# A change to a kernel

A Trainium2 kernel in Tile. Each change is traced through the code before it is run; then its result is given, and at the end why.

## The inputs

From the reference program:

~~~python
D_MODEL = 1024
BATCH = 1
SEQ = 512
DEPTH = 1
POOL_WINDOWS = (2, 4, 8, 16)
POOL_GROUPS = len(POOL_WINDOWS)
POOL_WIDTH = D_MODEL // 2
POOL_GW = POOL_WIDTH // POOL_GROUPS
N_HEADS = 16
HEAD_DIM = 64
N_KV_GROUPS = 2
HPG = N_HEADS // N_KV_GROUPS
NSA_WIDTH = N_HEADS * HEAD_DIM
KV_WIDTH = N_KV_GROUPS * HEAD_DIM
CMP_LEN = 32
CMP_STRIDE = 16
CMP_HIDDEN = 256
SEL_BLOCK = 64
N_SEL = 16
WINDOW = 512
Q_BLOCK = 64
SEL_BONUS = 1e4
NEG_INF = -1e30
ROPE_THETA = 10000.0
D_FF = 4 * D_MODEL
RMS_EPS = 1e-6
IN_SIZES = (POOL_WIDTH, NSA_WIDTH, KV_WIDTH, KV_WIDTH, KV_WIDTH, KV_WIDTH, KV_WIDTH, KV_WIDTH, 3 * N_HEADS, 2 * D_MODEL)
N_IN = sum(IN_SIZES)
IN_SPLITS = tuple(int(v) for v in np.cumsum(IN_SIZES)[:-1])
kernel_name = 'hybrid_pool_nsa_gated_trunk'
_drawn_inputs = setup_inputs
def setup_inputs(seed: int = 0) -> dict:
    key = jax.random.key(seed)
    ks = jax.random.split(key, 20)
    f32 = jnp.float32
    def nrm(k, shape, fan_in):
        return jax.random.normal(k, shape, f32) * (fan_in ** -0.5)
    return {
        'x': jax.random.normal(ks[0], (BATCH, SEQ, D_MODEL), f32),
        'norm_mix': 1.0 + 0.05 * jax.random.normal(ks[1], (DEPTH, D_MODEL), f32),
        'w_in': nrm(ks[2], (DEPTH, D_MODEL, N_IN), D_MODEL),
        'w_pool': nrm(ks[3], (DEPTH, POOL_GROUPS, POOL_GW, POOL_GW), POOL_GW),
        'pool_scale': 1.0 + 0.1 * jax.random.normal(ks[4], (DEPTH, POOL_WIDTH), f32),
        'pe_k': 0.1 * jax.random.normal(ks[5], (DEPTH, CMP_LEN, HEAD_DIM), f32),
        'pe_v': 0.1 * jax.random.normal(ks[6], (DEPTH, CMP_LEN, HEAD_DIM), f32),
        'w_ck1': nrm(ks[7], (DEPTH, CMP_LEN * HEAD_DIM, CMP_HIDDEN), CMP_LEN * HEAD_DIM),
        'w_ck2': nrm(ks[8], (DEPTH, CMP_HIDDEN, HEAD_DIM), CMP_HIDDEN),
        'w_cv1': nrm(ks[9], (DEPTH, CMP_LEN * HEAD_DIM, CMP_HIDDEN), CMP_LEN * HEAD_DIM),
        'w_cv2': nrm(ks[10], (DEPTH, CMP_HIDDEN, HEAD_DIM), CMP_HIDDEN),
        'w_proj_pool': nrm(ks[11], (DEPTH, POOL_WIDTH, D_MODEL), POOL_WIDTH),
        'w_proj_nsa': nrm(ks[12], (DEPTH, NSA_WIDTH, D_MODEL), NSA_WIDTH),
        'w_out': nrm(ks[13], (DEPTH, D_MODEL, D_MODEL), D_MODEL),
        'norm_mlp': 1.0 + 0.05 * jax.random.normal(ks[14], (DEPTH, D_MODEL), f32),
        'w_ff1': nrm(ks[15], (DEPTH, D_MODEL, D_FF), D_MODEL),
        'w_ff2': nrm(ks[16], (DEPTH, D_FF, D_MODEL), D_FF),
        'norm_final': 1.0 + 0.05 * jax.random.normal(ks[17], (D_MODEL,), f32),
    }
def setup_inputs(seed=0):
    import zlib
    import numpy as np
    out = dict(_drawn_inputs(seed))
    spreads = {}
    factors = {'pe_k': 8.0, 'pe_v': 3.605}
    for name, (base, spread) in spreads.items():
        noise = np.random.default_rng([zlib.crc32(name.encode()), seed]).standard_normal(out[name].shape)
        drawn = base * np.exp(spread * noise) if base else spread * noise
        out[name] = __import__('jax').numpy.asarray(drawn.astype(out[name].dtype))
    for name, factor in factors.items():
        out[name] = (out[name] * factor).astype(out[name].dtype)
    return out
~~~

## The kernel

This version passes the check below. Parts that the changes do not touch are left out, as marked.

~~~python
from collections import deque
from contextlib import ExitStack
import numpy as np
import concourse.bacc as bacc
import concourse.bass as bass
import concourse.tile as tile
from concourse import mybir
from concourse._compat import with_exitstack
from concourse.bass_utils import run_bass_kernel_spmd
from concourse.masks import make_identity
F32 = mybir.dt.float32
FR = mybir.dt.float32r
AF = mybir.ActivationFunctionType
ALU = mybir.AluOpType
AX = mybir.AxisListType
D = 1024
S = 512
DFF = 4096
NH = 16
NPAIR = NH // 2
DH = 64
NT = S // 128
BIG = 1e30
EPS = 1e-6
C_COS, C_SIN, C_MASK, C_COSC, C_SINC, C_RC, C_VAL, C_CM = 0, 512, 1024, 1536, 1568, 1600, 1616, 1620
N_CST = 1620 + 128
def shape_constants():
# ... lines 28 to 31 left out
    def tables(pos):
        ang = (inv[p % (DH // 2)][:, None] * pos.astype(np.float32)[None, :]).astype(np.float32)
        return np.cos(ang).astype(np.float32), (np.sin(ang).astype(np.float32) * sign)
# ... lines 35 to 38 left out
    c[:, C_COSC:C_COSC + 32], c[:, C_SINC:C_SINC + 32] = -cc / 8, -sc / 8
    c[:, C_RC:C_RC + 16] = 1.0 / np.arange(1, 17, dtype=np.float32)[None, :]
    tok = np.arange(NT)[None, :] * 128 + p[:, None]
    c[:, C_VAL:C_VAL + NT] = tok >= 31
# ... lines 43 to 47 left out
def trunk(ctx: ExitStack, tc: tile.TileContext, A, out):
    nc = tc.nc
    PE, ACT, DVE, POOL = nc.tensor, nc.scalar, nc.vector, nc.gpsimd
    PSUM = bass.MemoryType.PSUM
    def pool(name, **kw):
        return tc.tile_pool(name=name, bufs=1, reuse_waits="tile", **kw)
# ... lines 54 to 58 left out
    w_f1, w_f2 = A["w_ff1"][0], A["w_ff2"][0]
    cp = ctx.enter_context(pool("const"))
    wp = ctx.enter_context(pool("weights"))
    ctx.enter_context(tc.manual_schedule())
    ident = cp.tile([128, 128], F32, name="ident")
    eps_t = cp.tile([128, 1], F32, name="eps_t")
    R1 = cp.tile([128, 8, S], FR, name="R1")
    R2 = cp.tile([128, 8, S], FR, name="R2")
    MA = cp.tile([128, 8, S], F32, name="MA")
    GB = cp.tile([128, 8, S], F32, name="GB")
    GBf = GB.rearrange("p j t -> p (j t)")
    WL = []
    RAW = 4
    def add_w(key, ap):
        WL.append((key, ap))
    def cols(w, c0, n=128):
        return w[:, c0:c0 + n].rearrange("(k p) c -> p k c", p=128)
    def add_cols(key, w, c0):
        add_w(key, [(cols(w, c0), 0)])
    def add_rows(key, w, r0, c0):
        add_w(key, [(w[r0:r0 + 256, c0:c0 + 512].rearrange("(k p) c -> p k c", p=128), 0)])
    def add_key(k):
        i = int(k[-1]) if k[-1].isdigit() else None
        if k in IN_COLS:
            add_cols(k, w_in, IN_COLS[k])
# ... lines 84 to 86 left out
        elif k[0] == "V":
            k0, k1 = ((0, 3), (3, 6), (6, 8))[i]
            wv = w_in[k0 * 128:k1 * 128, :].rearrange("(k p) c -> p k c", p=128)
            add_w(k, [(wv[:, :, 1920:2048], 0), (wv[:, :, 2176:2352], 128)])
        elif k == "wpool":
            add_w(k, [(w_pool.rearrange("g c d -> c g d"), 0)])
        elif k[:2] == "pp":
            add_w(k, [(w_pp[:, 256 * i:256 * i + 256].rearrange("(k p) c -> p k c", p=128), 0)])
        else:
            c0 = {"u": 0, "q": 512, "ga": 2352, "gb": 3376}[k[:-1]]
            add_cols(k, w_in, c0 + 128 * i)
    IN_COLS = {"ck": 1536, "cv": 1664, "ks": 1792, "kw": 2048}
    P1 = ["ck", "ks", "u0", "wk0", "kw", "wk1", "u1", "wk2", "q0", "wk3", "cv", "u2", "wv0", "q1", "wv1", "u3", "wv2",
          "q2", "wv3", "V0", "V1", "V2", "wpool"] + [f"ga{j}" for j in range(8)] + [f"pp{j}" for j in range(4)]
    FILL2 = ["q3", "gb0", "q4", "gb1", "q5", "gb2", "q6", "gb3", "q7", "gb4", "gb5", "gb6", "gb7"]
    AFTER = 2
    for k in P1 + FILL2:
        add_key(k)
    for j in range(8):
        add_cols(f"pn{j}", w_pn, 128 * j)
    for h in range(2):
        for i in range(4):
            add_rows(f"wo{h}{i}", w_o, 256 * i, 512 * h)
# ... lines 110 to 118 left out
    def emit_load():
        i = st["load"]
        if i >= len(WL):
            return
        st["load"] += 1
        key, segs = WL[i]
        a = segs[0][0].shape[1]
        b = sum(s.shape[2] for s, _ in segs)
        assert a * b <= 1024
        t = wp.tile([128, 1024], F32, tag="raw", bufs=RAW, name=f"raw{i}")
        v = t[:, :a * b].rearrange("p (a b) -> p a b", a=a)
        for s, o in segs:
            nc.sync.dma_start(v[:, :, o:o + s.shape[2]], s)
        raws[i] = (t, a, b)
    part = {}
    def emit_prep_half():
        if "h" not in part:
            i = st["prep"]
            if i >= len(WL):
                return
            while st["load"] <= i:
                emit_load()
            if WL[i][0] in dest:
                h, l = dest[WL[i][0]][:2]
            else:
                h = wp.tile([128, 1024], FR, tag="wh", bufs=2, name=f"wh{i}")
                l = wp.tile([128, 1024], FR, tag="wl", bufs=2, name=f"wl{i}")
            part.update(h=h, l=l, half=0)
        i, h, l = st["prep"], part["h"], part["l"]
        t, a, b = raws[i]
        n = a * b
        cut = (a // 2) * b
        sl = slice(0, cut) if part["half"] == 0 else slice(cut, n)
        if sl.stop > sl.start:
            ACT.activation(h[:, sl], t[:, sl], AF.Copy)
            DVE.tensor_tensor(l[:, sl], t[:, sl], h[:, sl].bitcast(F32), op=ALU.subtract)
        if part["half"] == 0:
            part["half"] = 1
            return
        part.clear()
        st["prep"] += 1
        raws.pop(i)
        emit_load()
        hls[i] = (h[:, :n].rearrange("p (a b) -> p a b", a=a), l[:, :n].rearrange("p (a b) -> p a b", a=a))
    def ahead():
        i = st["prep"]
        if i >= len(WL) or i > st["use"] + 3:
            return
        place = dest.get(WL[i][0], (None, None, "ring"))[2]
        if any(dest.get(WL[j][0], (None, None, "ring"))[2] == place for j in range(st["use"], i)):
            return
        emit_prep_half()
    def use(key):
        i = st["use"]
        st["use"] += 1
        assert WL[i][0] == key, (WL[i][0], key)
        while st["prep"] <= i:
            emit_prep_half()
        return hls.pop(i)
    def mms(ps, prods, first=True, last=True):
        n = len(prods)
        for j, (a, b) in enumerate(prods):
            PE.matmul(ps, a, b, start=first and j == 0, stop=last and j == n - 1, skip_group_check=True)
    def split_products(aH, aL, bH, bL):
        return [(aH, bH), (aH, bL), (aL, bH)]
    def pieces(ps, prods, k=4):
        n = len(prods)
        step = (n + k - 1) // k
        for s in range(0, n, step):
            e = min(n, s + step)
            mms(ps, prods[s:e], first=s == 0, last=e == n)
            ahead()
            yield
    side = deque()
    def step_side():
        for _ in range(len(side)):
            g = side.popleft()
            try:
                next(g)
                side.append(g)
            except StopIteration:
                pass
    def drain_side():
        while side:
            step_side()
    def run(gen):
        for _ in gen:
            step_side()
    hT = (R1, R2)
    def fm_products(wH, wL, xT, sub=0, nk=8, tok=slice(0, S)):
        prods = []
        for k in range(nk):
            prods += split_products(wH[:, k, 128 * sub:128 * sub + 128], wL[:, k, 128 * sub:128 * sub + 128],
                                    xT[0][:, k, tok], xT[1][:, k, tok])
        return prods
    def fm_halves(keys, psp, posts, tag, xT):
        ws, ps = [], []
        for h in range(2):
            tok = slice(256 * h, 256 * h + 256)
            for i, k in enumerate(keys):
                if h == 0:
                    ws.append(use(k))
                    ps.append(psp.tile([128, S], F32, tag=tag[0], bufs=tag[1], name="psF"))
                prods = fm_products(ws[i][0], ws[i][1], xT, tok=tok)
                for j, (a, b) in enumerate(prods):
                    PE.matmul(ps[i][:, tok], a, b, start=h == 0 and j == 0, stop=h == 1 and j == len(prods) - 1,
                              skip_group_check=True)
                    if j % 12 == 11:
                        ahead()
                        step_side()
                if h == 1:
                    r = posts[i](ps[i])
                    if r is not None:
                        side.append(r)
                yield
    def fm(key, psp, post, xT=hT, sub=0, nk=8):
        wH, wL = use(key) if isinstance(key, str) else key
        ps = psp.tile([128, S], F32, tag="F", bufs=2, name="psF")
        yield from pieces(ps, fm_products(wH, wL, xT, sub, nk))
        r = post(ps)
        if r is not None:
            side.append(r)
    def bcast(v, n):
        return bass.AP(tensor=v.tensor, offset=v.offset, ap=[[0, 128], [1, n]])
    POOL.memset(eps_t, EPS)
    tick = cp.tile([128, 1], F32, name="tick")
    ACT.activation(tick, eps_t, AF.Sqrt)
    op = ctx.enter_context(pool("op"))
    oT = op.tile([128, 8, S], F32, name="oT")
    oTf = oT.rearrange("p j t -> p (j t)")
    at = ExitStack()
    ap = at.enter_context(pool("att"))
    cst = ap.tile([128, N_CST], F32, name="cst")
    KH = [ap.tile([128, 4, 2, 128], FR, name=f"KH{g}") for g in range(2)]
    KL = [ap.tile([128, 4, 2, 128], FR, name=f"KL{g}") for g in range(2)]
    VV = ap.tile([128, 4, 2, 2, 128], FR, name="VV")
    GT = ap.tile([128, NT, 48], F32, name="GT")
    KC = [ap.tile([128, 64], FR, name=f"KC{g}") for g in range(2)]
    VC = [[ap.tile([128, 128], FR, name=f"VC{g}{o}") for o in range(2)] for g in range(2)]
    PC = ap.tile([128, NT, 128], F32, name="PC")
    rows = oTf[0:36, 2080:2208]
    w2 = {kv: oTf[:, 2208 + 128 * i:2336 + 128 * i].rearrange("p (k c) -> p k c", k=2) for i, kv in enumerate("kv")}
    e1 = ExitStack()
    ps1 = e1.enter_context(pool("ps1", space=PSUM))
    c0 = ExitStack()
    p0 = c0.enter_context(pool("p0"))
    grow = p0.tile([1, D], F32, name="grow")
    ones = p0.tile([1, 128], F32, name="ones")
    gB = p0.tile([128, D], F32, name="gB0")
    xt = [p0.tile([128, D], F32, name=f"x{i}") for i in range(NT)]
    nc.sync.dma_start(xt[0], x_d[0:128, :])
    ACT.dma_start(xt[1], x_d[128:256, :])
    nc.sync.dma_start(grow, A["norm_mix"])
    emit_load()
    nc.sync.dma_start(xt[2], x_d[256:384, :])
    ACT.dma_start(xt[3], x_d[384:512, :])
    emit_load()
    nc.sync.dma_start(rows[0:16, :], A["pe_k"][0].rearrange("(j a) d -> j (a d)", a=2))
    nc.sync.dma_start(rows[16:32, :], A["pe_v"][0].rearrange("(j a) d -> j (a d)", a=2))
    nc.sync.dma_start(rows[32:36, :], A["pool_scale"][0].rearrange("(g c) -> g c", c=128))
    emit_load()
    emit_load()
    nc.sync.dma_start(cst, A["cst"])
    for kv in "kv":
        nc.sync.dma_start(w2[kv], A[f"w_c{kv}2"][0].rearrange("(k p) c -> p k c", p=128))
    make_identity(nc, ident)
    POOL.memset(ones, 1.0)
    psg = [ps1.tile([128, 512], F32, tag="M", bufs=2, name="psM") for _ in range(2)]
    for h in range(2):
        PE.matmul(psg[h], ones, grow[:, 512 * h:512 * h + 512], start=True, stop=True)
        ACT.activation(gB[:, 512 * h:512 * h + 512], psg[h], AF.Copy)
    rr = [p0.tile([128, 3], F32, name=f"r{i}") for i in range(NT)]
    trs = {}
    def sums0(i):
        junk = p0.tile([128, D], F32, tag="junk", bufs=1, name="junk")
        ACT.activation(junk, xt[i], AF.Square, accum_out=rr[i][:, 0:1])
        ACT.activation(rr[i][:, 1:2], rr[i][:, 0:1], AF.Sqrt, bias=eps_t, scale=1.0 / D)
        DVE.reciprocal(rr[i][:, 2:3], rr[i][:, 1:2])
        eng = DVE
        for h in range(2):
            c = slice(512 * h, 512 * h + 512)
            eng.scalar_tensor_tensor(xt[i][:, c], xt[i][:, c], rr[i][:, 2:3], gB[:, c], op0=ALU.mult, op1=ALU.mult)
    def turn0(i):
        trs[i] = []
        for a in range(2):
            pt = ps1.tile([128, 4, 128], F32, tag="V", bufs=4, name="psTr")
            for k in range(4):
                PE.transpose(pt[:, k, :], xt[i][:, 512 * a + 128 * k:512 * a + 128 * k + 128], ident)
            trs[i].append(pt)
    def evac0(i):
        sl = slice(128 * i, 128 * i + 128)
        for a in range(2):
            ks = slice(4 * a, 4 * a + 4)
            ACT.activation(hT[0][:, ks, sl], trs[i][a], AF.Copy)
            DVE.tensor_tensor(hT[1][:, ks, sl], trs[i][a], hT[0][:, ks, sl].bitcast(F32), op=ALU.subtract)
    sums0(0)
    sums0(1)
# ... lines 316 to 325 left out
    emit_prep_half()
    evac0(2)
    first_posts = []
    first = fm_halves(("ck", "ks"), ps1, (lambda ps: first_posts[0](ps), lambda ps: first_posts[1](ps)), ("F", 2), hT)
    next(first)
    turn0(3)
    evac0(3)
    c0.close()
    ACT.activation(tick, eps_t, AF.Sigmoid)
    cosT, sinT = cst[:, C_COS:C_COS + S], cst[:, C_SIN:C_SIN + S]
    cmask = cst[:, C_MASK:C_MASK + S]
    POOL.memset(PC, 0.0)
    for r in VC:
        for v in r:
            POOL.memset(v.bitcast(F32), 0.0)
    scored = {"pairs": 0, "rope": 0}
    def rope(ps, scale, done, after=0):
        scored["rope"] += 1
        xr = ap.tile([128, S], F32, tag="rx", bufs=1, name="rx")
        sw = ap.tile([128, S], F32, tag="rs", bufs=1, name="rs")
        ACT.activation(xr, ps, AF.Copy, scale=scale)
        for b in range(4):
            a = b ^ 1
            nc.sync.dma_start(sw[32 * b:32 * b + 32, :], xr[32 * a:32 * a + 32, :])
        yield
        hs = [slice(0, S // 2), slice(S // 2, S)]
        for c in hs:
            POOL.tensor_tensor(xr[:, c], xr[:, c], cosT[:, c], op=ALU.mult)
            yield
        for c in hs:
            POOL.tensor_tensor(sw[:, c], sw[:, c], sinT[:, c], op=ALU.mult)
            yield
        for c in hs:
            yield
            DVE.tensor_tensor(xr[:, c], xr[:, c], sw[:, c], op=ALU.add)
        while scored["pairs"] < after:
            yield
        for _ in done(xr):
            yield
        scored["rope"] -= 1
    def k_done(br):
        def done(k):
            for g in range(2):
                src = k[64 * g:64 * g + 64, :].rearrange("p (a b) -> p a b", a=4)
                for h in range(2):
                    ACT.activation(KH[g][64 * h:64 * h + 64, :, br, :], src, AF.Copy)
                yield
                for h in range(2):
                    DVE.tensor_tensor(KL[g][64 * h:64 * h + 64, :, br, :], src,
                                      KH[g][64 * g:64 * g + 64, :, br, :].bitcast(F32), op=ALU.subtract)
        return done
    Q = {}
    def q_done(p):
        def done(q):
            t = ap.tile([128, 2, S], FR, tag="Q", bufs=3, name="Q")
            DVE.tensor_copy(t[0:64, 0, :], q[0:64, :])
            DVE.tensor_copy(t[64:128, 1, :], q[64:128, :])
            yield
            DVE.tensor_tensor(t[64:128, 0, :], q[0:64, :], t[0:64, 0, :].bitcast(F32), op=ALU.subtract)
            yield
            DVE.tensor_tensor(t[0:64, 1, :], q[64:128, :], t[64:128, 1, :].bitcast(F32), op=ALU.subtract)
            Q[p] = t
        return done
    with ExitStack() as c1:
        p1 = c1.enter_context(pool("p1"))
        w2d = p1.tile([128, 2, 2, 128], F32, name="w2d")
        for h in range(2):
            POOL.tensor_scalar(w2d[:, :, 0, 64 * h:64 * h + 64], w2["k"], 1.0, 1.0, op0=ALU.mult, op1=ALU.mult)
            for e in range(2):
                POOL.tensor_scalar(w2d[:, :, 1, 64 * h + 32 * e:64 * h + 32 * e + 32],
                                   w2["k"][:, :, 32 - 32 * e:64 - 32 * e], 1.0, 1.0, op0=ALU.mult, op1=ALU.mult)
        pec = p1.tile([128, 36], F32, name="pec")
        wkt = [p1.tile([128, 1024], FR, name=f"wkt{e}") for e in range(2)]
        for k in P1:
            if k[:2] in ("wk", "wv"):
                dest[k] = wkt + ["wkt"]
        def cmp_first(kv):
            def post(ps):
                b0 = 0 if kv == "k" else 2048
                kc = GBf[:, b0:b0 + 1024].rearrange("p (g t) -> p g t", g=2)
                for g in range(2):
                    ACT.activation(kc[0:64, g, :], ps[64 * g:64 * g + 64, :], AF.Copy)
                    ACT.activation(kc[64:128, g, 0:S - 1], ps[64 * g:64 * g + 64, 1:S], AF.Copy)
                a = GBf[:, b0 + 1024:b0 + 2048].rearrange("p (j n) -> p j n", j=16)
                POOL.memset(a[:, :, 31:64:32], 0.0)
                o = 0 if kv == "k" else 16
                for g in range(2):
                    v = bass.AP(tensor=kc.tensor, offset=kc[:, g, :].offset,
                                ap=[list(kc.ap[0]), [2, 16], [16, 31]])
                    DVE.tensor_tensor(a[:, :, 32 * g:32 * g + 31], v,
                                      pec[:, o:o + 16, None].to_broadcast([128, 16, 31]), op=ALU.add)
                t = p1.tile([128, 16, 128], FR, tag="cA", bufs=1, name="cA")
                DVE.tensor_copy(t[:, :, 0:64], a)
                DVE.tensor_tensor(t[:, :, 64:128], a, t[:, :, 0:64].bitcast(F32), op=ALU.subtract)
                cA[kv] = t
            return post
        cA = {}
        cps = {}
        def cmp_mlp1(kv, i):
            if i == 0:
                cps[kv] = ps1.tile([128, 256], F32, tag="V", bufs=4, name="psC1")
            ps = cps[kv]
            wH, wL = use(f"w{kv}{i}")
            for k in range(4):
                for w in (wH, wL):
                    PE.matmul(ps, cA[kv][:, 4 * i + k, :], w[:, k, :], start=i == 0 and k == 0 and w is wH,
                              stop=i == 3 and k == 3 and w is wL, skip_group_check=True)
            ahead()
            yield
            ahead()
            if i == 3:
                side.append(cmp_rest(kv, ps))
        def cmp_rest(kv, ps):
            t = oTf[0:64, 1056:2080].rearrange("p (a n) -> p a n", a=4)
            z, b, c = t[:, 0], t[:, 1], t[:, 2]
            ACT.activation(b, ps[64:128, :], AF.Copy)
            DVE.tensor_tensor(z, ps[0:64, :], b, op=ALU.add)
            yield
            DVE.tensor_tensor(b, z, z, op=ALU.mult)
            DVE.tensor_scalar(b, b, 0.044715, 1.0, op0=ALU.mult, op1=ALU.add)
            DVE.tensor_tensor(b, b, z, op=ALU.mult)
            ACT.activation(c, b, AF.Tanh, scale=float(np.sqrt(2.0 / np.pi).astype(np.float32)))
            yield
            DVE.scalar_tensor_tensor(b, c, 1.0, z, op0=ALU.add, op1=ALU.mult)
            yield
            yield
            yield
            pt = ps1.tile([128, 2, 64], F32, tag="M", bufs=2, name="psM")
            for i in range(2):
                PE.transpose(pt[:, i, :], b[:, 128 * i:128 * i + 128], ident[0:64, 0:64])
            gt = p1.tile([128, 2, 64], F32, tag="cg", bufs=2, name="cg")
            ACT.activation(gt, pt, AF.Copy, scale=0.5)
            yield
            yield
            pm = ps1.tile([128, 2, 64], F32, tag="M", bufs=2, name="psM")
            if kv == "k":
                for e in range(2):
                    for i in range(2):
                        PE.matmul(pm[:, e, :], w2d[:, i, e, :], gt[:, i, :], start=i == 0, stop=i == 1,
                                  skip_group_check=True)
                yield
                kk = p1.tile([128, 2, 64], F32, name="kk")
                for e, o in ((0, C_COSC), (1, C_SINC)):
                    DVE.tensor_tensor(kk[:, e, :].rearrange("p (g n) -> p g n", g=2),
                                      pm[:, e, :].rearrange("p (g n) -> p g n", g=2),
                                      cst[:, None, o:o + 32].to_broadcast([128, 2, 32]), op=ALU.mult)
                DVE.tensor_tensor(kk[:, 0, :], kk[:, 0, :], kk[:, 1, :], op=ALU.add)
                for g in range(2):
                    DVE.tensor_copy(KC[g][:, 0:32], kk[:, 0, 32 * g:32 * g + 32])
                    DVE.tensor_tensor(KC[g][:, 32:64], kk[:, 0, 32 * g:32 * g + 32], KC[g][:, 0:32].bitcast(F32),
                                      op=ALU.subtract)
            else:
                for i in range(2):
                    PE.matmul(pm[0:64, 0, :], gt[:, i, :], w2["v"][:, i, :], start=i == 0, stop=i == 1,
                              skip_group_check=True)
                yield
                for g in range(2):
                    for o in range(2):
                        r = slice(32 * o, 32 * o + 32)
                        DVE.tensor_copy(VC[g][o][r, 0:64], pm[32 * g:32 * g + 32, 0, :])
                        DVE.tensor_tensor(VC[g][o][r, 64:128], pm[32 * g:32 * g + 32, 0, :],
                                          VC[g][o][r, 0:64].bitcast(F32), op=ALU.subtract)
        wpl = [p1.tile([128, 4, 128], FR, name=f"wpl{e}") for e in range(2)]
        dest["wpool"] = [w.rearrange("p g c -> p (g c)") for w in wpl] + ["wpool"]
        yd = [p1.tile([128, 4, S], FR, name=f"yd{e}") for e in range(2)]
        def pool_mix(g):
            def post(ps):
                w = 2 << g
                u = oTf[:, 528 * (g % 2):528 * (g % 2) + 528]
                DVE.memset(u[:, 0:16], 0.0)
                ACT.activation(u[:, 16:], ps, AF.Copy)
                yield
                cur = u
                sh = 1
                while sh < w:
                    nx = GBf[:, 2560 + 528 * (sh % 3 - 1):2560 + 528 * (sh % 3)]
                    eng = DVE if sh == 1 else POOL
                    eng.tensor_tensor(nx[:, sh:], cur[:, sh:], cur[:, 0:16 + S - sh], op=ALU.add)
                    eng.tensor_copy(nx[:, 0:sh], u[:, 0:sh])
                    cur = nx
                    sh *= 2
                    yield
                d = GBf[:, 2048:2560]
                DVE.scalar_tensor_tensor(d, cur[:, 16:], 1.0 / w, u[:, 16:], op0=ALU.mult, op1=ALU.subtract)
                DVE.tensor_tensor(d[:, 0:w], cur[:, 16:16 + w], cst[:, C_RC:C_RC + w], op=ALU.mult)
                DVE.tensor_tensor(d[:, 0:w], d[:, 0:w], u[:, 16:16 + w], op=ALU.subtract)
                DVE.tensor_copy(yd[0][:, g, :], d)
                DVE.tensor_tensor(yd[1][:, g, :], d, yd[0][:, g, :].bitcast(F32), op=ALU.subtract)
            return post
        def project_v():
            psv = [ps1.tile([128, 304], F32, tag="V", bufs=4, name=f"psV{i}") for i in range(NT)]
            for i in range(3):
                wH, wL = use(f"V{i}")
                nk = wH.shape[1]
                for t in range(NT):
                    sl = slice(128 * t, 128 * t + 128)
                    prods = []
                    for k in range(nk):
                        prods += split_products(hT[0][:, 3 * i + k, sl], hT[1][:, 3 * i + k, sl], wH[:, k, :],
                                                wL[:, k, :])
                    mms(psv[t], prods, first=i == 0, last=i == 2)
                    ahead()
                    yield
            for t in range(NT):
                pv = psv[t][:, 0:256].rearrange("p (b g d) -> p b g d", b=2, g=2)
                ACT.activation(VV[:, t, :, :, 0:64], pv, AF.Copy)
                DVE.tensor_tensor(VV[:, t, :, :, 64:128], pv, VV[:, t, :, :, 0:64].bitcast(F32), op=ALU.subtract)
                ACT.activation(GT[:, t, :], psv[t][:, 256:304], AF.Sigmoid)
        def pool_out(g):
            ps = ps1.tile([128, S], F32, tag="F", bufs=2, name="psF")
            mms(ps, split_products(wpl[0][:, g, :], wpl[1][:, g, :], yd[0][:, g, :], yd[1][:, g, :]))
            sc = pec[:, 32 + g:33 + g]
            ACT.activation(yd[0][:, g, :], ps, AF.Copy, scale=sc)
            DVE.scalar_tensor_tensor(yd[1][:, g, :], ps, sc, yd[0][:, g, :].bitcast(F32), op0=ALU.mult,
                                     op1=ALU.subtract)
        first_posts += [cmp_first("k"), lambda ps: rope(ps, -0.125, k_done(0))]
        next(first)
        pr = ps1.tile([128, 36], F32, tag="M", bufs=2, name="psM")
        PE.transpose(pr, rows, ident[0:36, 0:36])
        DVE.tensor_copy(pec, pr)
        for _ in first:
            pass
        for k in P1[2:]:
            i = int(k[-1]) if k[-1].isdigit() else None
            if k == "kw":
                run(fm(k, ps1, lambda ps: rope(ps, -0.125, k_done(1))))
            elif k == "cv":
                run(fm(k, ps1, cmp_first("v")))
            elif k[0] == "w" and k != "wpool":
                run(cmp_mlp1(k[1], i))
            elif k[0] == "u":
                run(fm(k, ps1, pool_mix(i)))
            elif k[0] == "q":
                run(fm(k, ps1, lambda ps, i=i: rope(ps, 1.0, q_done(i))))
            elif k == "V0":
                run(project_v())
            elif k == "wpool":
                use(k)
            elif k[:2] == "ga":
                def post(ps, j=i):
                    ACT.activation(MA[:, j, :], ps, AF.Sigmoid)
                run(fm(k, ps1, post))
                if i < 4:
                    pool_out(i)
            elif k[:2] == "pp":
                w = use(k)
                for e in range(2):
                    def post(ps, jj=2 * i + e):
                        DVE.tensor_tensor(MA[:, jj, :], ps, MA[:, jj, :], op=ALU.mult)
                    run(fm(w, ps1, post, xT=yd, sub=e, nk=4))
        drain_side()
    e1.close()
    with ExitStack() as c2:
        p2 = c2.enter_context(pool("p2"))
        ps2 = c2.enter_context(pool("ps2", space=PSUM))
        def fill2():
            for k in FILL2:
                i = int(k[-1])
                if k[0] == "q":
                    while scored["rope"]:
                        yield True
                    post = (lambda i: lambda ps: rope(ps, 1.0, q_done(i), i - 2))(i)
                else:
                    def post(ps, i=i):
                        ACT.activation(GB[:, i, :], ps, AF.Copy)
                yield from fm(k, ps2, post)
        filler = fill2()
        fdone = [0]
        def fill(n=1):
            for _ in range(n):
                if next(filler, True):
                    return False
                fdone[0] += 1
            return True
        PTc = {}
        def cmp_scores(p):
            g = p // 4
            ps = ps2.tile([128, NT, 2, 64], F32, tag="S", bufs=3, name="psC")
            for qb in range(NT):
                for h in range(2):
                    PE.matmul(ps[:, qb, h, :], Q[p][:, h, 128 * qb:128 * qb + 128], KC[g], start=True, stop=True,
                              skip_group_check=True)
            w = p2.tile([128, NT, 2, 64], F32, tag="cw", bufs=1, name="cw")
            s8 = p2.tile([128, 3, 8], F32, tag="c8", bufs=1, name="c8")
            ACT.activation(w, ps, AF.Copy)
            cm = cst[:, C_CM:C_CM + 128].rearrange("p (q n) -> p q n", q=NT)
            wl = w[:, :, :, 0:32]
            wf = w.rearrange("p q h n -> p (q h) n")[:, :, 0:32]
            yield
            POOL.tensor_tensor(wl, wl, w[:, :, :, 32:64], op=ALU.add)
            for h in range(2):
                POOL.tensor_tensor(w[:, :, h, 0:32], w[:, :, h, 0:32], cm, op=ALU.add)
            yield
            yield
            DVE.tensor_reduce(s8[:, 0, :], wf, axis=AX.X, op=ALU.min)
            yield
            POOL.tensor_tensor(wf, wf, s8[:, 0, :, None].to_broadcast([128, 8, 32]), op=ALU.subtract)
            yield
            ACT.activation(wl, wl, AF.Exp, scale=-1.0)
            yield
            DVE.tensor_reduce(s8[:, 1, :], wf, axis=AX.X, op=ALU.add)
            DVE.reciprocal(s8[:, 2, :], s8[:, 1, :])
            r = s8[:, 2, :].rearrange("p (q h) -> p q h", q=NT)
            DVE.tensor_tensor(r, r, GT[:, :, 6 * p:6 * p + 6:3], op=ALU.mult)
            DVE.tensor_tensor(r, r, cst[:, C_VAL:C_VAL + NT, None].to_broadcast([128, NT, 2]), op=ALU.mult)
            yield
            POOL.tensor_tensor(PC[:, :, 0:64].rearrange("p q (h n) -> p q h n", h=2), wl,
                               r[:, :, :, None].to_broadcast([128, NT, 2, 32]), op=ALU.mult)
            yield
            yield
            pt = ps2.tile([128, S], F32, tag="T", bufs=2, name="psT")
            for qb in range(NT):
                PE.transpose(pt[:, 128 * qb:128 * qb + 128], PC[:, qb, :], ident)
            t = p2.tile([128, 2, S], FR, tag="pc", bufs=1, name="pc")
            ACT.activation(t[:, 0, :], pt, AF.Copy)
            DVE.tensor_tensor(t[:, 1, :], pt, t[:, 0, :].bitcast(F32), op=ALU.subtract)
            PTc[p] = t
        slots = []
        for p in range(NPAIR):
            for qb in (0, 1):
                for h in range(2):
                    slots.append((p, 0, None, qb, h))
            for br in range(2):
                for qb in (2, 3):
                    for h in range(2):
                        slots.append((p, 1, br, qb, h))
        live = {}
        PT = {}
        O = {}
        def score_pe(i):
            p, half, br, qb, h = slots[i]
            g = p // 4
            nb = qb + 1
            ps = ps2.tile([128, S], F32, tag="S", bufs=3, name="psS")
            q = Q[p][:, h, 128 * qb:128 * qb + 128]
            for K, a in ((KH[g], True), (KL[g], False)):
                if half == 0:
                    rhs, n = K[:, 0:nb, :, :], 256 * nb
                else:
                    rhs, n = K[:, 0:nb, br, :], 128 * nb
                PE.matmul(ps[:, 0:n], q, rhs, start=a, stop=not a, skip_group_check=True)
            live[i] = ps
        def blocks(i):
            p, half, br, qb, h = slots[i]
            nb = qb + 1
            if half == 0:
                return [(b, 128 * nb * b, nb) for b in range(2)]
            return [(br, 0, nb)]
        def smax(i):
            p, half, br, qb, h = slots[i]
            ps = live[i]
            sm = p2.tile([128, 3, 2], F32, tag="sm", bufs=4, name="sm")
            P = p2.tile([128, S], F32, tag="P", bufs=5, name="P")
            for e, (b, o, nb) in enumerate(blocks(i)):
                n = 128 * nb
                if half == 0:
                    s = ps[:, 0:2 * n].rearrange("p (a b c) -> p a b c", b=2, c=128)[:, :, b, :]
                else:
                    s = ps[:, 0:n].rearrange("p (a c) -> p a c", c=128)
                m = cmask[:, S - n:].rearrange("p (a c) -> p a c", c=128)
                DVE.tensor_tensor_reduce(out=s, in0=s, in1=m, scale=1.0, scalar=3e38, op0=ALU.add, op1=ALU.min,
                                         accum_out=sm[:, 0, e:e + 1])
            live[i] = (ps, sm, P)
        def expo(i):
            p, half, br, qb, h = slots[i]
            ps, sm, P = live[i]
            for e, (b, o, nb) in enumerate(blocks(i)):
                n = 128 * nb
                if half == 0:
                    s = ps[:, 0:2 * n].rearrange("p (a b c) -> p a b c", b=2, c=128)[:, :, b, :]
                else:
                    s = ps[:, 0:n].rearrange("p (a c) -> p a c", c=128)
                ACT.activation(P[:, o:o + n].rearrange("p (a c) -> p a c", c=128), s, AF.Exp,
                               bias=sm[:, 0, e:e + 1], scale=-1.0, accum_out=sm[:, 1, e:e + 1])
        def weight(i):
            p, half, br, qb, h = slots[i]
            ps, sm, P = live[i]
            head = 2 * p + h
            bl = blocks(i)
            nb_ = len(bl)
            c = 3 * head + 1 + bl[0][0]
            DVE.reciprocal(sm[:, 2, 0:nb_], sm[:, 1, 0:nb_])
            DVE.tensor_tensor(sm[:, 2, 0:nb_], sm[:, 2, 0:nb_], GT[:, qb, c:c + nb_], op=ALU.mult)
            for e, (b, o, nb) in enumerate(bl):
                n = 128 * nb
                POOL.tensor_scalar(P[:, o:o + n], P[:, o:o + n], sm[:, 2, e:e + 1], 1.0, op0=ALU.mult, op1=ALU.mult)
        def pt_tile(i):
            p, half, br, qb, h = slots[i]
            key = (p, br, qb)
            if key not in PT:
                PT[key] = [p2.tile([128, 4, 2, 128], FR, tag=f"PT{e}", bufs=3, name="PT") for e in range(2)]
            return PT[key]
        def turn_pe(i):
            p, half, br, qb, h = slots[i]
            ps, sm, P = live[i]
            n = sum(b[2] for b in blocks(i))
            pt = ps2.tile([128, S], F32, tag="T", bufs=2, name="psT")
            for j in range(n):
                PE.transpose(pt[:, 128 * j:128 * j + 128], P[:, 128 * j:128 * j + 128], ident)
            live[i] = (pt, n)
        def turn_views(i):
            h = slots[i][4]
            pt, n = live[i]
            tH, tL = pt_tile(i)
            return pt[:, 0:128 * n].rearrange("p (a c) -> p a c", c=128), tH[:, 0:n, h, :], tL[:, 0:n, h, :]
        def turn_hi(i):
            src, dH, dL = turn_views(i)
            ACT.activation(dH, src, AF.Copy)
        def turn_lo(i):
            src, dH, dL = turn_views(i)
            DVE.tensor_tensor(dL, src, dH.bitcast(F32), op=ALU.subtract)
            live.pop(i)
        def pv(i):
            p, half, br, qb, h = slots[i]
            g = p // 4
            if (p, half) not in O:
                O[p, half] = [ps2.tile([128, 2, 2, 128], F32, tag="O", bufs=1, name="psO"), 2 if half == 0 else 4]
# ... lines 743 to 757 left out
        def o_evac(p, half):
            ps = O.pop((p, half))[0]
            t = p2.tile([64, 2, 2, 128], F32, tag="ot", bufs=1, name="ot")
            ACT.activation(t, ps[64:128], AF.Copy)
            for h in range(2):
                DVE.tensor_tensor(oT[64 * h:64 * h + 64, p, 256 * half:256 * half + 256].rearrange(
                    "p (q c) -> p q c", q=2), ps[0:64, :, h, :], t[:, :, h, :], op=ALU.add)
# ... lines 765 to 771 left out
        after = deque()
        LAG, PLAG = 4, 2
# ... lines 774 to 812 left out
    OT = (p3.tile([128, 8, S], FR, name="OH"), p3.tile([128, 8, S], FR, name="OL"))
# ... lines 814 to 816 left out
    X1 = [p3.tile([128, D], F32, name=f"x1_{t}") for t in range(NT)]
    gB = p3.tile([128, D], F32, name="gB1")
    sq = p3.tile([128, NT, 8], F32, name="sq")
# ... lines 820 to 822 left out
    def bank():
        return ps3.tile([128, S], F32, tag="B", bufs=8, name="psB")
    def fm3(key, post, xT):
        wH, wL = use(key)
        ps = bank()
        for _ in pieces(ps, fm_products(wH, wL, xT)):
            step_side()
        post(ps)
    def tm3(key, half, aT, post):
        ps = [bank() for _ in range(NT)]
        for i in range(4):
            wH, wL = use(f"{key}{half}{i}")
            for t in range(NT):
# ... lines 836 to 843 left out
                step_side()
    def tm3_resident(key, half, aT, post):
        ws = [use(f"{key}{half}{i}") for i in range(4)]
        for t in range(NT):
            ps = bank()
            sl = slice(128 * t, 128 * t + 128)
            prods = []
            for k in range(8):
                wH, wL = ws[k // 2]
                prods += split_products(aT[0][:, k, sl], aT[1][:, k, sl], wH[:, k % 2, :], wL[:, k % 2, :])
            for _ in pieces(ps, prods):
                step_side()
            post(t, ps)
    def keep(keys, tiles):
        for i, k in enumerate(keys):
            dest[k] = [t.rearrange("p k c -> p (k c)")[:, 1024 * i:1024 * i + 1024] for t in tiles] + [k]
    p4 = ctx.enter_context(pool("p4"))
    def add_x(t, h, ps):
        DVE.tensor_tensor(X1[t][:, 512 * h:512 * h + 512], ps, X1[t][:, 512 * h:512 * h + 512], op=ALU.add)
    def square_sum(t, h):
        junk = p4.tile([128, 512], F32, tag="junk", bufs=1, name="junk")
        ACT.activation(junk, X1[t][:, 512 * h:512 * h + 512], AF.Square, accum_out=sq[:, t, h:h + 1])
        if h == 0:
            DVE.tensor_scalar(sq[:, t, 2:3], sq[:, t, 0:1], 1.0 / D, EPS, op0=ALU.mult, op1=ALU.add)
    def normed(t, out_t):
        ACT.activation(sq[:, t, 3:4], sq[:, t, 1:2], AF.Sqrt, bias=sq[:, t, 2:3], scale=1.0 / D)
        DVE.reciprocal(sq[:, t, 4:5], sq[:, t, 3:4])
        for h in range(2):
            c = slice(512 * h, 512 * h + 512)
            DVE.scalar_tensor_tensor(out_t[:, c], X1[t][:, c], sq[:, t, 4:5], gB[:, c], op0=ALU.mult, op1=ALU.mult)
    with ExitStack() as c3:
        q3 = c3.enter_context(pool("q3"))
        mT = (q3.tile([128, 8, S], FR, name="mH"), q3.tile([128, 8, S], FR, name="mL"))
# ... lines 877 to 881 left out
            def post(ps, j=j):
                DVE.tensor_tensor(GB[:, j, :], ps, GB[:, j, :], op=ALU.mult)
                DVE.tensor_tensor(GB[:, j, :], GB[:, j, :], MA[:, j, :], op=ALU.add)
                ACT.activation(mT[0][:, j, :], GB[:, j, :], AF.Copy)
                DVE.tensor_tensor(mT[1][:, j, :], GB[:, j, :], mT[0][:, j, :].bitcast(F32), op=ALU.subtract)
            fm3(f"pn{j}", post, OT)
        def post0(t, ps):
            add_x(t, 0, ps)
            square_sum(t, 0)
        tm3("wo", 0, mT, post0)
        def to_fm(t):
            xs = q3.tile([128, D], F32, tag="xs", bufs=1, name="xs")
# ... lines 894 to 907 left out
        def post1(t, ps):
            PS1[t] = ps
            g = to_fm(t)
            next(g)
            side.append(g)
        tm3_resident("wo", 1, mT, post1)
    a4 = ctx.enter_context(pool("a4"))
    for c in range(4):
        aT = [a4.tile([128, 8, S], FR, tag=f"a{e}", bufs=1, name="aT") for e in range(2)]
        def act_post(j, aT):
            def post(ps):
                r = p4.tile([128, S], F32, tag="r", bufs=1, name="r")
                ACT.activation(r, ps, AF.Relu)
                ACT.activation(r, r, AF.Square)
                ACT.activation(aT[0][:, j, :], r, AF.Copy)
                DVE.tensor_tensor(aT[1][:, j, :], r, aT[0][:, j, :].bitcast(F32), op=ALU.subtract)
            return post
# ... lines 925 to 935 left out
            def post0(t, ps):
                add_x(t, 0, ps)
                square_sum(t, 0)
            def post1(t, ps):
                add_x(t, 1, ps)
                square_sum(t, 1)
                o = MA[:, 2 * t:2 * t + 2, :].rearrange("p j c -> p (j c)")
                normed(t, o)
                nc.sync.dma_start(out_d[128 * t:128 * t + 128, :], o)
# ... lines 945 to 947 left out
NAMES = ["x", "norm_mix", "w_in", "w_pool", "pool_scale", "pe_k", "pe_v", "w_ck1", "w_ck2", "w_cv1", "w_cv2",
         "w_proj_pool", "w_proj_nsa", "w_out", "norm_mlp", "w_ff1", "w_ff2", "norm_final"]
def kernel(**inputs):
    arrays = {n: np.ascontiguousarray(np.asarray(inputs[n])) for n in NAMES}
    arrays["cst"] = shape_constants()
    nc = bacc.Bacc("TRN2", target_bir_lowering=False, num_devices=1)
    A = {n: nc.dram_tensor(n, v.shape, mybir.dt.from_np(v.dtype), kind="ExternalInput").ap()
         for n, v in arrays.items()}
    out = nc.dram_tensor("out_0_dram", (1, S, D), F32, kind="ExternalOutput").ap()
    with tile.TileContext(nc) as tc:
        trunk(tc, A, out)
    nc.compile()
    r = run_bass_kernel_spmd(nc, [arrays], core_ids=[0])
    return r.results[0]["out_0_dram"]
~~~

## The check

Each version is built for the chip and then run in the instruction-level simulator with its race detector on. The run must end, and the outputs must be finite and agree with the reference within bounds. A version can fail by a data race, a semaphore race, a deadlock, NaN or inf, wrong values, a read of memory that it has not written, or a refusal by the build. The simulator fills memory that was never written with NaN and refuses most reads of bytes that still belong to an earlier tile. Tile gives a tile its slot at its first write; tiles of one tag take their slots in the order in which the code first writes them, while other ready work may be reordered; a deadlock over slots is found when the kernel is built.

## Change 1, to the kernel above

~~~diff
--- before.py
+++ after.py
@@ -96,8 +96,8 @@
             c0 = {"u": 0, "q": 512, "ga": 2352, "gb": 3376}[k[:-1]]
             add_cols(k, w_in, c0 + 128 * i)
     IN_COLS = {"ck": 1536, "cv": 1664, "ks": 1792, "kw": 2048}
-    P1 = ["ck", "ks", "u0", "wk0", "kw", "wk1", "u1", "wk2", "q0", "wk3", "cv", "u2", "wv0", "q1", "wv1", "u3", "wv2",
-          "q2", "wv3", "V0", "V1", "V2", "wpool"] + [f"ga{j}" for j in range(8)] + [f"pp{j}" for j in range(4)]
+    P1 = ("ck ks u0 wk0 u1 wk1 kw wk2 u2 wk3 cv u3 wv0 q0 wv1 V0 V1 V2 wv2 q1 wv3 wpool ga0 ga1 q2 "
+          "ga2 ga3 ga4 ga5 ga6 ga7 pp0 pp1 pp2 pp3").split()
     FILL2 = ["q3", "gb0", "q4", "gb1", "q5", "gb2", "q6", "gb3", "q7", "gb4", "gb5", "gb6", "gb7"]
     AFTER = 2
     for k in P1 + FILL2:
@@ -131,6 +131,7 @@
             nc.sync.dma_start(v[:, :, o:o + s.shape[2]], s)
         raws[i] = (t, a, b)
     part = {}
+    mode = {"pool": False}
     def emit_prep_half():
         if "h" not in part:
             i = st["prep"]
@@ -151,7 +152,8 @@
         sl = slice(0, cut) if part["half"] == 0 else slice(cut, n)
         if sl.stop > sl.start:
             ACT.activation(h[:, sl], t[:, sl], AF.Copy)
-            DVE.tensor_tensor(l[:, sl], t[:, sl], h[:, sl].bitcast(F32), op=ALU.subtract)
+            eng = POOL if part["half"] and mode["pool"] else DVE
+            eng.tensor_tensor(l[:, sl], t[:, sl], h[:, sl].bitcast(F32), op=ALU.subtract)
         if part["half"] == 0:
             part["half"] = 1
             return
@@ -266,9 +268,9 @@
     ones = p0.tile([1, 128], F32, name="ones")
     gB = p0.tile([128, D], F32, name="gB0")
     xt = [p0.tile([128, D], F32, name=f"x{i}") for i in range(NT)]
+    nc.sync.dma_start(grow, A["norm_mix"])
     nc.sync.dma_start(xt[0], x_d[0:128, :])
     ACT.dma_start(xt[1], x_d[128:256, :])
-    nc.sync.dma_start(grow, A["norm_mix"])
     emit_load()
     nc.sync.dma_start(xt[2], x_d[256:384, :])
     ACT.dma_start(xt[3], x_d[384:512, :])
@@ -286,7 +288,7 @@
     psg = [ps1.tile([128, 512], F32, tag="M", bufs=2, name="psM") for _ in range(2)]
     for h in range(2):
         PE.matmul(psg[h], ones, grow[:, 512 * h:512 * h + 512], start=True, stop=True)
-        ACT.activation(gB[:, 512 * h:512 * h + 512], psg[h], AF.Copy)
+        DVE.tensor_copy(gB[:, 512 * h:512 * h + 512], psg[h])
     rr = [p0.tile([128, 3], F32, name=f"r{i}") for i in range(NT)]
     trs = {}
     def sums0(i):
@@ -332,6 +334,7 @@
     evac0(3)
     c0.close()
     ACT.activation(tick, eps_t, AF.Sigmoid)
+    mode["pool"] = True
     cosT, sinT = cst[:, C_COS:C_COS + S], cst[:, C_SIN:C_SIN + S]
     cmask = cst[:, C_MASK:C_MASK + S]
     POOL.memset(PC, 0.0)
@@ -340,7 +343,8 @@
             POOL.memset(v.bitcast(F32), 0.0)
     scored = {"pairs": 0, "rope": 0}
     def rope(ps, scale, done, after=0):
-        scored["rope"] += 1
+        assert not scored["rope"]
+        scored["rope"] = 1
         xr = ap.tile([128, S], F32, tag="rx", bufs=1, name="rx")
         sw = ap.tile([128, S], F32, tag="rs", bufs=1, name="rs")
         ACT.activation(xr, ps, AF.Copy, scale=scale)
@@ -362,24 +366,25 @@
             yield
         for _ in done(xr):
             yield
-        scored["rope"] -= 1
+        scored["rope"] = 0
     def k_done(br):
         def done(k):
             for g in range(2):
-                src = k[64 * g:64 * g + 64, :].rearrange("p (a b) -> p a b", a=4)
+                r = [slice(64 * h, 64 * h + 64) for h in range(2)]
+                src = k[r[g], :].rearrange("p (a b) -> p a b", a=4)
                 for h in range(2):
-                    ACT.activation(KH[g][64 * h:64 * h + 64, :, br, :], src, AF.Copy)
+                    ACT.activation(KH[g][r[h], :, br, :], src, AF.Copy)
                 yield
-                for h in range(2):
-                    DVE.tensor_tensor(KL[g][64 * h:64 * h + 64, :, br, :], src,
-                                      KH[g][64 * g:64 * g + 64, :, br, :].bitcast(F32), op=ALU.subtract)
+                DVE.tensor_tensor(KL[g][r[g], :, br, :], src, KH[g][r[g], :, br, :].bitcast(F32), op=ALU.subtract)
+                yield
+                ACT.activation(KL[g][r[1 - g], :, br, :], KL[g][r[g], :, br, :].bitcast(F32), AF.Copy)
         return done
     Q = {}
     def q_done(p):
         def done(q):
             t = ap.tile([128, 2, S], FR, tag="Q", bufs=3, name="Q")
-            DVE.tensor_copy(t[0:64, 0, :], q[0:64, :])
-            DVE.tensor_copy(t[64:128, 1, :], q[64:128, :])
+            ACT.activation(t[0:64, 0, :], q[0:64, :], AF.Copy)
+            ACT.activation(t[64:128, 1, :], q[64:128, :], AF.Copy)
             yield
             DVE.tensor_tensor(t[64:128, 0, :], q[0:64, :], t[0:64, 0, :].bitcast(F32), op=ALU.subtract)
             yield
@@ -401,12 +406,11 @@
                 dest[k] = wkt + ["wkt"]
         def cmp_first(kv):
             def post(ps):
-                b0 = 0 if kv == "k" else 2048
-                kc = GBf[:, b0:b0 + 1024].rearrange("p (g t) -> p g t", g=2)
+                kc = GBf[:, 0:1024].rearrange("p (g t) -> p g t", g=2)
                 for g in range(2):
                     ACT.activation(kc[0:64, g, :], ps[64 * g:64 * g + 64, :], AF.Copy)
                     ACT.activation(kc[64:128, g, 0:S - 1], ps[64 * g:64 * g + 64, 1:S], AF.Copy)
-                a = GBf[:, b0 + 1024:b0 + 2048].rearrange("p (j n) -> p j n", j=16)
+                a = GBf[:, 1024:2048].rearrange("p (j n) -> p j n", j=16)
                 POOL.memset(a[:, :, 31:64:32], 0.0)
                 o = 0 if kv == "k" else 16
                 for g in range(2):
@@ -445,6 +449,7 @@
             DVE.tensor_scalar(b, b, 0.044715, 1.0, op0=ALU.mult, op1=ALU.add)
             DVE.tensor_tensor(b, b, z, op=ALU.mult)
             ACT.activation(c, b, AF.Tanh, scale=float(np.sqrt(2.0 / np.pi).astype(np.float32)))
+            yield
             yield
             DVE.scalar_tensor_tensor(b, c, 1.0, z, op0=ALU.add, op1=ALU.mult)
             yield
@@ -487,10 +492,15 @@
                                           VC[g][o][r, 0:64].bitcast(F32), op=ALU.subtract)
         wpl = [p1.tile([128, 4, 128], FR, name=f"wpl{e}") for e in range(2)]
         dest["wpool"] = [w.rearrange("p g c -> p (g c)") for w in wpl] + ["wpool"]
+        POOL.memset(GBf[:, 2560:2576], 0.0)
+        POOL.memset(GBf[:, 3088:3104], 0.0)
         yd = [p1.tile([128, 4, S], FR, name=f"yd{e}") for e in range(2)]
+        mixing = []
         def pool_mix(g):
             def post(ps):
                 w = 2 << g
+                assert not mixing
+                mixing.append(g)
                 u = oTf[:, 528 * (g % 2):528 * (g % 2) + 528]
                 DVE.memset(u[:, 0:16], 0.0)
                 ACT.activation(u[:, 16:], ps, AF.Copy)
@@ -499,18 +509,18 @@
                 sh = 1
                 while sh < w:
                     nx = GBf[:, 2560 + 528 * (sh % 3 - 1):2560 + 528 * (sh % 3)]
-                    eng = DVE if sh == 1 else POOL
-                    eng.tensor_tensor(nx[:, sh:], cur[:, sh:], cur[:, 0:16 + S - sh], op=ALU.add)
-                    eng.tensor_copy(nx[:, 0:sh], u[:, 0:sh])
+                    POOL.tensor_tensor(nx[:, sh:], cur[:, sh:], cur[:, 0:16 + S - sh], op=ALU.add)
                     cur = nx
                     sh *= 2
                     yield
                 d = GBf[:, 2048:2560]
                 DVE.scalar_tensor_tensor(d, cur[:, 16:], 1.0 / w, u[:, 16:], op0=ALU.mult, op1=ALU.subtract)
-                DVE.tensor_tensor(d[:, 0:w], cur[:, 16:16 + w], cst[:, C_RC:C_RC + w], op=ALU.mult)
-                DVE.tensor_tensor(d[:, 0:w], d[:, 0:w], u[:, 16:16 + w], op=ALU.subtract)
-                DVE.tensor_copy(yd[0][:, g, :], d)
-                DVE.tensor_tensor(yd[1][:, g, :], d, yd[0][:, g, :].bitcast(F32), op=ALU.subtract)
+                yield
+                POOL.tensor_tensor(d[:, 0:w], cur[:, 16:16 + w], cst[:, C_RC:C_RC + w], op=ALU.mult)
+                POOL.tensor_tensor(d[:, 0:w], d[:, 0:w], u[:, 16:16 + w], op=ALU.subtract)
+                ACT.activation(yd[0][:, g, :], d, AF.Copy)
+                POOL.tensor_tensor(yd[1][:, g, :], d, yd[0][:, g, :].bitcast(F32), op=ALU.subtract)
+                mixing.clear()
             return post
         def project_v():
             psv = [ps1.tile([128, 304], F32, tag="V", bufs=4, name=f"psV{i}") for i in range(NT)]
~~~

### Trace

1. The diff, hunk by hunk.
 - `P1` is reordered: `u1`, `kw`, `u3`, `q0`, `q1`, `q2` move, and `V0 V1 V2` now stand between `wv1` and `wv2`. This touches WL order and PSUM tags F, V, M.
 - `mode` and `emit_prep_half`: the second half of a low part goes to POOL.
 - `grow` is loaded first, and gB is evacuated by DVE.
 - `rope`: a flag with an assert. `k_done`: one subtract, then an ACT copy across partitions. `q_done`: ACT copies.
 - `cmp_first`: k and v share GBf[0:2048].
 - `cmp_rest`: one more yield.
 - `pool_mix`: zeroed prefixes at GBf 2560 and 3088, work moved to POOL and ACT, a `mixing` assert.

2. Weight order. `use` asserts `WL[i][0] == key`, and WL is built from P1. The consuming loop walks `P1[2:]`. At `V0` it calls `project_v`, which uses V0, V1, V2; the items "V1" and "V2" match no branch. Next comes wv2. The strings agree, so no assert fires here. `add_key` is partly left out, but its keys are unchanged.

3. Does the rope assert hold? `rope` is a generator, so the assert runs at its first next. Its own yields number 7 (one after the DMAs, two cos, two sin, two in the add loop). `k_done` now yields 4 times, so a k rope needs 12 nexts; a q rope needs 10.
 - rope(ks) is queued at the end of `first`. u0 gives 4 steps, wk0 1, u1 4, wk1 1, and kw 4: the 12th falls inside kw. rope(kw) is appended after kw's last step, so the flag is 0.
 - rope(kw) then gets wk2 1, u2 4, wk3 1, cv 4, u3 4: finished inside u3. q0 comes later.
 - rope(q0): wv1 1, then 12 from `project_v`: finished.
 - rope(q1): wv3 1, ga0 4, ga1 4, q2 4 = 13, against 10 needed. rope(q2) is appended after q2. The assert holds throughout phase 1, and `drain_side` empties the rest. In phase 2 `fill2` yields while the flag is set.

4. Does the mixing assert hold? `pool_mix(g)` needs g+4 nexts. g=0 needs 4: wk0 1 plus u1 4. g=1 needs 5: wk1 1 plus kw 4, exactly 5, before u2. g=2 needs 6: wk3 1, cv 4, u3's first. g=3 needs 7 and gets wv0, q0, wv1 and more. It never meets a busy list.

5. Prefix zeros. For sh=1 and 4, `nx` is GBf[2560:3088]; for sh=2 and 8 it is [3088:3616]. `nx[:, sh:]` is written and `nx[:, 0:sh]` is left alone. Are columns 0 to sh-1 zero? The memsets cover 16 columns each. Later writes to columns sh to 15 add zeros to zeros, since u[:, 0:16] is 0. Formerly cmp_first("v") wrote 2048 to 4095; now it stays below 2048, so the zeros survive. No unwritten byte is read.

6. `cmp_first` sharing. Largest index read in kc is 2*15 + 16*30 = 510; the upper half is written for 0 to 510. The v pass overwrites GBf after k's readers, and Tile tracks that tensor's accesses. cA has one slot; v's cA is written after wk3's matmuls in code order. Closed by the order `wk3 cv`.

7. Engine legality. The new POOL operands are raw, wh/wl, GBf, oTf, yd and cst, all SBUF; the Trainium skill's PSUM page bars GpSimd from PSUM, and none of these is there. DVE reads one PSUM operand for gB. The KL copy reads partitions r[g] just written and writes the other half, in the same tile, as tracked accesses.

8. PSUM tag V, `bufs=4`. Writers: the eight psTr tiles (finished), psC1 for k, psC1 for v, then psV0 to psV3. Tags F 2, M 2 and V 4 use all 8 banks. When are these tiles live in the new order?
 - psC1(k) is first written at wk0; its last read is in `cmp_rest`, queued after wk3, which has a few steps to drain before V0: cv 4, u3 4, wv0 1 and more. The reads of ps are in its first next, so this slot is free.
 - psC1(v) is created in `if i == 0: cps[kv] = ps1.tile(... tag="V", bufs=4 ...)` at wv0. Accumulation continues at wv1, wv2 and wv3, with `stop=i == 3 and k == 3`. Its readers run in `cmp_rest`, appended only after wv3.
 - In the old order V0 stood after wv3. In the new one `project_v` runs between wv1 and wv2, so psC1(v) is held throughout.

9. Following `project_v` with that slot held. At i=0: t=0 writes psV0, second of four slots; t=1 writes psV1, third; t=2 writes psV2, fourth; t=3 must first-write psV3 and finds none. Which holder can release?
 - psV0, psV1 and psV2 are released after their evacuation, and that loop (`for t in range(NT): pv = ...`) is traced after all 12 groups; psV0 still needs its i=1 and i=2 matmuls.
 - psC1(v) needs wv2 and wv3, traced after psV3's matmuls.
 All of those matmuls sit on PE behind psV3's first matmul. In the written order PE cannot pass it.

10. Could reordering let wv2 and wv3 go first? The context enters `tc.manual_schedule()`, whose name points to the written order. Even the V chain cannot supply a slot: psV0 needs V2's weights, whose wh slot (bufs=2, after V0 and V1) waits for V0's readers, psV3's matmul among them. Only hoisting wv2, wv3 and `cmp_rest` ahead of the blocked work would escape, with their prep, and `emit_prep_half` places V2's prep before theirs on ACT. In written order the cycle stands: psV3 waits for psC1(v) or a psV tile, and each of those waits for instructions behind psV3.

11. Remaining places. `emit_prep_half` with POOL reads the h half that ACT wrote, tracked by tile. DVE gB and the `grow` order only shift time.

12. Weighing. The asserts, prefixes and operands close on counted steps. The fault is five live tiles on a tag of four slots, present on every run of the written order and found while the kernel is being built, before any numeric check. The forecast is a slot deadlock at psV3.

Verdict before the run: it deadlocks (chance of passing: 4 in 100).

### Result

The version deadlocked.

~~~text
DeadlockException: Deadlock detected!
Tile wh17_884 (needed by I-886, InstActivation from kernel.py::154) is waiting for a slot of tag 'wh' of pool 'weights' (bufs=2); all of that tag's slots are held by wh15_765, wh16_832.
Tile psV3_822 (needed by I-865, InstMatmult from kernel.py::183) is waiting for a slot of tag 'V' of pool 'ps1' (bufs=4); all of that tag's slots are held by psC1_736, psV0_819, psV1_820, psV2_821.
Tile raw21_899 (needed by I-900, InstDMACopy from kernel.py::131) is waiting for a slot of tag 'raw' of pool 'weights' (bufs=4); all of that tag's slots are held by raw17_715, raw18_756, raw19_786, raw20_852.
If the tiles on a line above must be live at the same time, raise bufs= for their tag or give some of them another tag.
  line 967, in kernel: with tile.TileContext(nc) as tc:
~~~

## Trying a fix

Steps 8 and 9 found it: I-865 is psV3's first matmul; psC1_736 is the v accumulator among tag V's four holders, beside psV0_819 to psV2_821. wh17_884 and raw21_899 wait behind it. A slot outside V for psC1 keeps the new `P1` order.

~~~diff
--- before.py
+++ after.py
@@ -428,5 +428,5 @@
         def cmp_mlp1(kv, i):
             if i == 0:
-                cps[kv] = ps1.tile([128, 256], F32, tag="V", bufs=4, name="psC1")
+                cps[kv] = ps1.tile([128, 256], F32, tag="M", bufs=2, name="psC1")
             ps = cps[kv]
             wH, wL = use(f"w{kv}{i}")
~~~

`project_v` gets all four V slots, and PSUM stays at 8 banks. In M, psC1(v) holds one slot from wv0 to wv3; `cmp_rest("k")` uses the other for `pt`, freed by the `gt` copy before `pm` needs it. Each psC1 is last read in `cmp_rest`'s first step, before that generator's own `pt`. The remaining risk is a hidden fault in the moved POOL or ACT work, which the deadlock kept from running. Chance of passing: 87 in 100.

The patched version passed the check.

The run confirms the cure: the check passes once psC1 leaves tag `V`, and the moved POOL and ACT work passes with it. The patched version was not run on a chip. It keeps the whole change, the new `P1` included. What it gives up is a slot: from wv0 until the first step of `cmp_rest`, psC1 for v holds one of the two `M` slots, so the products of `cmp_rest` for k, in `pm`, have only the other. The fix's text also puts `pt` of k beside psC1 for v. In written order, `pt` is filled and copied to `gt` during `u3`, in the seventh step of `cmp_rest`, before `wv0` first writes psC1 for v.

## Why change 1 failed

The deciding rule, that a tile waits until a slot of its tag is free, comes from the message; the lifetimes come from the code.

Before the change `V0` followed `wv3`. `project_v` wrote psV0's first group and yielded, and `cmp_rest` then ran its first step, which holds both reads of psC1. That slot was therefore released by instructions written ahead of psV3's first matmul.

On a chip. The build stops while the instructions are being ordered, so no program exists and nothing reaches a chip.

On a chip. The build stops while the instructions are being ordered, so no program exists and nothing reaches a chip.

The trace in hindsight. The forecast was right, by the real cause. Steps 8 and 9 decided it.

Two steps are false. Step 1's list of the items of `P1` that move leaves out `u2`, which goes from after `cv` to before `wk3`. Step 7: "The new POOL operands are raw, wh/wl, GBf, oTf, yd and cst" leaves out the tiles which `dest` hands to `emit_prep_half`, `wkt` and `wpl` among them; they are SBUF too.

Step 10 read the order from the name `manual_schedule`, a guess; the message bears out the jam, `wh17` included.

The exception points at the `with tile.TileContext` line, where scheduling happens on exit, so the code was traced through and the asserts of steps 2 to 4 held. The failing version computed no values; the patched version, with the same `P1`, passed the comparison.

To carry over. When a reorder moves a block that takes tiles of a tag into the lifetime of another tile of that tag, count the tiles live from first write to last reader against `bufs`, and check whether each release is written behind the blocked write.
